# A change to a kernel

A Trainium2 kernel in raw Bass. Each change is traced through the code before it is run; then its result is given, and at the end why.

## The inputs

From the reference program:

~~~python
D_MODEL = 1024
BATCH = 1
SEQ = 256
DEPTH = 4
GRID_W = 64
CTX_LEN = 256
N_MIXERS = 3
EPS = 1e-6
NEG_INF = -1e30
ROPE_BASE = 10000.0
ADA_STD = 0.02
A_HEADS = 16
A_KV_HEADS = 4
A_HEAD_DIM = 64
A_WINDOW = 128
A_BLOCK = 128
A_WIDTH = A_HEADS * A_HEAD_DIM
A_KV_WIDTH = A_KV_HEADS * A_HEAD_DIM
A_IN = 2 * A_WIDTH + 2 * A_KV_WIDTH
B_HEADS = 8
B_NOPE = 128
B_ROPE = 64
B_VDIM = 128
B_Q_RANK = 256
B_KV_RANK = 128
B_BLOCK = 128
B_WIDTH = B_HEADS * B_VDIM
B_IN = B_Q_RANK + B_KV_RANK + B_ROPE + B_WIDTH
C_HEADS = 4
C_QK_DIM = 128
C_V_DIM = 256
C_QK_WIDTH = C_HEADS * C_QK_DIM
C_WIDTH = C_HEADS * C_V_DIM
C_CONV = 5
C_CHUNK = 128
C_IN = 2 * C_QK_WIDTH + 3 * C_WIDTH + 4 * C_HEADS
F_BIAS = 3.0
DEPTH_2 = 1
ATTN_HEADS = 8
ATTN_HD = 64
ATTN_WIDTH = ATTN_HEADS * ATTN_HD
DILATED_PATTERNS = ((128, 1), (512, 4), (2048, 16))
ATTN_BLOCK = 128
DN_HEADS = 4
DN_KD = 128
DN_VD = 128
DN_QK_WIDTH = DN_HEADS * DN_KD
DN_V_WIDTH = DN_HEADS * DN_VD
CONV_K = 4
DN_CHUNK = 64
def setup_inputs(seed=0):
    out = dict(first_inputs(seed))
    for name, value in second_inputs(seed + 1).items():
        if name != "x":
            out[name + "_2"] = value
    return out
def setup_inputs(seed=0):
    import zlib
    import numpy as np
    out = dict(_drawn_inputs(seed))
    spreads = {}
    factors = {'l0_sink': 8.0,
     'l1_g_qa': 3.266,
     'l3_sink': 8.0,
     'norm1_w_2': 4.444,
     'dt_bias_2': 4.01,
     'dn_norm_w_2': 7.798,
     'b_router_2': 64.0,
     'b1_2': 64.0,
     'b2_2': 64.0,
     'norm2_w_2': 8.0}
    for name, (base, spread) in spreads.items():
        noise = np.random.default_rng([zlib.crc32(name.encode()), seed]).standard_normal(out[name].shape)
        drawn = base * np.exp(spread * noise) if base else spread * noise
        out[name] = jnp.asarray(drawn.astype(out[name].dtype))
    for name, factor in factors.items():
        out[name] = (out[name] * factor).astype(out[name].dtype)
    return out
~~~

## The kernel

This version passes the check below. Parts that the changes do not touch are left out, as marked.

~~~python
from contextlib import ExitStack
import concourse.bass as bass
from concourse import mybir
F32 = mybir.dt.float32
I32 = mybir.dt.int32
U32 = mybir.dt.uint32
ALU = mybir.AluOpType
ACT = mybir.ActivationFunctionType
AX = mybir.AxisListType.X
P = 128
D = 1024
KT = D // P
LAT = 256
CTX = 256
TOK = LAT + CTX
TT = TOK // P
# ... lines 17 to 22 left out
        self.sem, self.base = sem, 0
    def at(self, n):
        return self.base + n
    def passed(self, n):
        self.base += n
class Chain:
    def __init__(self, sem):
        self.sem, self.n = sem, 0
# ... lines 31 to 33 left out
    def link(self, eng, ins):
        self.add(ins)
        eng.wait_ge(self.sem, self.n)
class WeightStream:
# ... lines 38 to 40 left out
    def add(self, name, w, cuts=None):
        self.first[name] = len(self.chunks)
        rows, cols = w.shape
# ... lines 44 to 101 left out
    at, n = {}, 0
    for k, v in tabs.items():
        at[k] = (n, n + v.shape[1])
        n += v.shape[1]
    return np.concatenate([np.asarray(v, np.float32) for v in tabs.values()], 1), at
# ... lines 107 to 115 left out
def layers_and_experts_kernel(nc, t, consts_at, out):
    ctx = ExitStack()
    with ctx:
        def sb(name, shape, dt=F32):
            return ctx.enter_context(nc.sbuf_tensor(name, shape, dt))
        def sem(name):
            return Signal(ctx.enter_context(nc.semaphore(name)))
        XT = sb("XT", [P, KT, TOK])
        HT = sb("HT", [P, KT, TOK])
        RING_N = SLOTS * KT * CH
        ARENA_N = 22656
        BIG = sb("BIG", [P, RING_N + ARENA_N])
        PW = sb("PW", [P, 4096])
        n_const = consts_at["partition"][1]
        CONST = sb("CONST", [P, n_const])
        COLS = sb("COLS", [P, 3, P])
# ... lines 132 to 145 left out
            def take(self, *shape):
                n = 1
                for s in shape:
                    n *= s
                v = BIG[:, RING_N + self.at:RING_N + self.at + n]
                self.at += n
                assert self.at <= ARENA_N, self.at
                names = "abcd"[:len(shape)]
                return v.rearrange(f"p ({' '.join(names)}) -> p {' '.join(names)}",
                                   **dict(zip(names, shape))) if len(shape) > 1 else v
        YT = BIG[:, RING_N:RING_N + KT * TOK].rearrange("p (k t) -> p k t", k=KT)
        SQ = BIG[:, RING_N + KT * TOK:RING_N + 2 * KT * TOK].rearrange("p (k t) -> p k t", k=KT)
        PS = ctx.enter_context(nc.psum_tensor("PS", [P, 8, 512], F32))
# ... lines 159 to 161 left out
        ident, ones = const("ident"), const("ones")
# ... lines 163 to 165 left out
        for r, rows in enumerate(VECTOR_ROWS):
            n = 0
            for name, k in rows:
                col_at[name] = (r, n, n + k)
                n += k
        def col(name):
            r, a, b = col_at[name]
            return COLS[:, r, a:b]
# ... lines 174 to 199 left out
        ws.add("w_in_2", t["w_in_2"][:, 1536:3072])
        for part in (slice(3584, 3592), slice(0, 1536), slice(3072, 3584)):
            ws.add("w_in_2_rest", t["w_in_2"][:, part])
        ws.add("w_out_2", t["w_out_2"])
        ws.first["end"] = len(ws.chunks)
        BESIDE = {0: [(0, 4), (0, 5)] + [(1, c) for c in range(6)], 1: [(2, c) for c in range(6)], 2: [(3, c) for c in range(6)] + [(4, c) for c in range(8, 12)],
                  3: [(4, c) for c in range(8)]}
        dve_chain = Chain(ctx.enter_context(nc.semaphore("dve_chain")))
        act_chain = Chain(ctx.enter_context(nc.semaphore("act_chain")))
        pool_chain = Chain(ctx.enter_context(nc.semaphore("pool_chain")))
        names = ("vectors_loaded first_loaded early_loaded0 early_loaded1 early_summed early_reduced tokens_loaded consts_loaded late_loaded transposed transposed_taken cond_ready squares_ready squares_added "
                 "square_sum_ready rms_ready inverse_ready rstd_ready scaled_ready tile_ready tile_taken rope_mixed rope_taken "
                 "scores_ready max_ready exp_ready scores_used probs_ready probs_turned turned_copied heads_ready "
                 "heads_taken rows_copied columns_ready columns_taken h_ready normed_ready residual_ready a_ready b_ready c_ready d_ready e_ready f_ready g_ready i_ready j_ready k_ready").split()
        S = {n: sem(n) for n in names}
        def at(name, n):
            return S[name].sem, S[name].at(n)
        def tile_signals(ends):
            said, n = [], 0
            for chunk in ends:
                n += chunk is None
                said.append(at("tile_ready", n) if chunk is None else (chunk_used.sem, chunk + 1))
            return said, n
        class Modulations:
            def __init__(self, job, rows, bank, sizes, early=0, places=None, before=0):
                self.job, self.rows, self.bank = job, rows, bank
# ... lines 226 to 236 left out
            def load(self, sp, j):
                l, c = self.job[j]
                if j >= 2:
                    sp.wait_ge(*at("early_summed", j - 1))
# ... lines 241 to 243 left out
            def sum_rows(self, dve, a, b):
                for x in range(a, b):
                    j, k = x // KT, x % KT
                    two = self.job[j][0] < 4
                    if k == 0:
                        dve.wait_ge(*at(f"early_loaded{j % 2}", 32 * (j // 2 + 1)))
                        if j >= 3:
                            dve.wait_ge(*at("early_reduced", j - 2))
                    for h in range(2) if two else [k % 2]:
# ... lines 253 to 259 left out
                        if k == KT - 1 and h == 1:
                            ins.then_inc(S["early_summed"].sem, 1)
# ... lines 262 to 264 left out
            def reduce(self, pe, j):
                pe.wait_ge(*at("early_summed", j + 1))
# ... lines 267 to 273 left out
                ins.then_inc(S["early_reduced"].sem, 1)
# ... lines 275 to 278 left out
            def multiply(self, pe, j):
                chunk, (b, m) = self.ring(j), self.place(j)
                ws.wait(pe, chunk)
                if m == 0 and b >= 1:
                    pe.wait_ge(*at("columns_taken", self.before + b))
# ... lines 284 to 291 left out
            def copy(self, act, b):
                if self.last(b) < self.early:
                    act.wait_ge(*at("early_reduced", self.early))
                else:
                    act.wait_ge(chunk_used.sem, self.ring(self.last(b)) + 1)
                nc.scalar.copy(self.rows, self.sums()).then_inc(S["rows_copied"].sem, 1)
# ... lines 298 to 305 left out
            def take(self, dve, b):
                dve.wait_ge(*at("columns_ready", self.before + b + 1))
                first, end = self.starts[b], self.starts[b + 1]
                turned = self.sums()[:, 0:12 * self.size(b)].rearrange("p (q h m s) -> p q m h s", q=2, h=2, m=self.size(b))
                j = first
                while j < end:
                    l, c = self.job[j]
                    n = 1
                    while j + n < end and self.job[j + n] == (l, c + n):
                        n += 1
                    s = slice(2, 3) if l == 4 else slice(0, 2)
                    bias = col("b_ada_2" if l == 4 else f"l{l}_b_ada")[:, 4 * c:4 * (c + n)].rearrange("p (m h q) -> p q m h", h=2, q=2)
                    dst = modulation(l)[:, 4 * c:4 * (c + n), :].rearrange("p (m h q) s -> p q m h s", h=2, q=2)
                    for q in range(2):
                        ins = nc.vector.tensor_tensor(dst[:, q], turned[:, q, j - first:j - first + n, :, s],
                                                      bias[:, q].unsqueeze(3).to_broadcast([P, n, 2, s.stop - s.start]), ALU.add)
                        if j + n < end or q == 0:
                            dve_chain.add(ins)
                    j += n
                ins.then_inc(S["columns_taken"].sem, 1)
# ... lines 326 to 339 left out
            def passed(self):
                for n in ("rows_copied", "columns_ready", "columns_taken"):
                    S[n].passed(self.batches)
                for n in ("early_summed", "early_reduced"):
                    S[n].passed(self.early)
                for n in ("early_loaded0", "early_loaded1"):
                    S[n].passed(16 * self.early)
# ... lines 347 to 351 left out
        LATENT, CONTEXT, ALL = slice(0, LAT), slice(LAT, TOK), slice(0, TOK)
        def square(act, k, tok, sq):
            nc.scalar.activation(sq[:, k, tok], XT[:, k, tok], ACT.Square).then_inc(S["squares_ready"].sem, 1)
        def sum_squares(pe, tok, sums, sq):
            for k in range(KT):
                pe.wait_ge(*at("squares_ready", k + 1))
                ins = nc.tensor.matmul(sums, ones, sq[:, k, tok], start=(k == 0), stop=(k == KT - 1))
            ins.then_inc(S["square_sum_ready"].sem, 1)
        def add_squares(pool, tok):
            for k in range(1, KT):
                pool.wait_ge(*at("squares_ready", k + 1))
# ... lines 363 to 365 left out
            ins.then_inc(S["squares_added"].sem, 1)
        def add_halves(dve, tok):
            dve.wait_ge(*at("squares_ready", KT))
            nc.vector.tensor_tensor(SQ[:, 0:4, tok], SQ[:, 0:4, tok], SQ[:, 4:KT, tok], ALU.add).then_inc(S["squares_added"].sem, 1)
        def sum_halves(pe, tok, sums):
            pe.wait_ge(*at("squares_added", 1))
            for k in range(4):
                ins = nc.tensor.matmul(sums, ones, SQ[:, k, tok], start=(k == 0), stop=(k == 3))
            ins.then_inc(S["square_sum_ready"].sem, 1)
        def sum_added(pe, tok, sums):
            pe.wait_ge(*at("squares_added", 1))
            nc.tensor.matmul(sums, ones, SQ[:, 0, tok], start=True, stop=True).then_inc(S["square_sum_ready"].sem, 1)
        def root(act, sums, tok, nth=0):
            act.wait_ge(*at("square_sum_ready", nth + 1))
            nc.scalar.activation(RMS[:, tok], sums, ACT.Sqrt, bias=const("eps"), scale=1.0 / D).then_inc(S["rms_ready"].sem, 1)
        def inverse(dve, tok, nth=0):
            dve.wait_ge(*at("rms_ready", nth + 1))
            dve_chain.link(dve, nc.vector.reciprocal(RSTD[:, tok], RMS[:, tok]))
        def residual(dve, tok):
            for k in range(KT):
                dve_chain.link(dve, nc.vector.tensor_tensor(YT[:, k, tok], YT[:, k, tok], RSTD[:, tok], ALU.mult))
                nc.vector.tensor_tensor(XT[:, k, tok], YT[:, k, tok], XT[:, k, tok], ALU.add).then_inc(S["residual_ready"].sem, 1)
        def norm_gain(dve, l, g_pre, streams, part=0, a=0, b=KT):
            m = modulation(l)[:, 3 * KT * part:, :]
            dve_chain.link(dve, nc.vector.scalar_tensor_tensor(GAIN[:, a:b, 0:streams], m[:, KT + a:KT + b, :], 1.0,
                                                               col(g_pre)[:, a:b].unsqueeze(2).to_broadcast([P, b - a, streams]),
                                                               ALU.add, ALU.mult))
        def norm_rows(dve, tok, rows=range(KT)):
            for k in rows:
                nc.vector.tensor_tensor(HT[:, k, tok], XT[:, k, tok], RSTD[:, tok], ALU.mult).then_inc(S["normed_ready"].sem, 1)
        def modulate_rows(act, l, s, tok, nth=0, part=0, rows=range(KT)):
            for k in rows:
# ... lines 398 to 400 left out
        def norm_vector(dve, l, g_pre, streams, part=0):
            norm_gain(dve, l, g_pre, streams, part)
            for tok in (LATENT, CONTEXT)[:streams]:
                norm_rows(dve, tok)
        def norm_scalar(act, l, streams, part=0):
            for s, tok in enumerate((LATENT, CONTEXT)[:streams]):
                modulate_rows(act, l, s, tok, nth=s, part=part)
        def context_vector(dve):
# ... lines 409 to 412 left out
            norm_rows(dve, CONTEXT)
        def context_scalar(act, l, evict=None):
            root(act, PS[:, 6, 0:LAT], CONTEXT)
            for k in range(KT):
                act.wait_ge(*at("residual_ready", k + 1))
                square(act, k, CONTEXT, SQ)
# ... lines 419 to 426 left out
        def first_tiles(pe, pending, tiles, product):
            if pending:
                nc.tensor.matmul(PS[:, 6, 0:LAT], ones, SQ[:, 0, CONTEXT], start=True, stop=True).then_inc(
                    S["square_sum_ready"].sem, 1)
            for s, tok in enumerate((LATENT, CONTEXT)):
# ... lines 432 to 442 left out
                            ins.then_inc(done[0], 1)
        def norm_passed(streams, pending=False):
            S["normed_ready"].passed(KT if pending else KT * streams)
            S["h_ready"].passed(KT if pending else KT * streams)
            if pending:
                S["residual_ready"].passed(KT)
                S["squares_ready"].passed(KT)
                S["squares_added"].passed(1)
# ... lines 451 to 467 stand in the diff
                sp.dma_start(BC[:], t["broadcast_row"].partition_broadcast(P)).then_inc(S["late_loaded"].sem, 16)
                sp.dma_start(CONST[:, early:], t["consts"][:, early:]).then_inc(S["late_loaded"].sem, 16)
            @block.gpsimd
            def _(pool):
                nc.gpsimd.memset(COND[:], 0.0).then_inc(S["a_ready"].sem, 1)
                pool_chain.link(pool, nc.gpsimd.memset(UNIT[:], 0.0))
# ... lines 474 to 499 stand in the diff
                    mods.multiply(pe, j)
                mods.turn(pe, 0)
            @block.scalar
# ... lines 503 to 536 stand in the diff
            tiles = [(s, m) for s in range(streams) for m in range(KT)]
            done, n_plain = tile_signals([first + m // 4 if s == streams - 1 and m % 4 == 3 else None for s, m in tiles])
            beside = streams == 2
            with nc.Block() as block:
                @block.sync
                def _(sp):
                    ws.load_until(sp, first + 2)
                @block.gpsimd
# ... lines 545 to 548 left out
                def _(pe):
                    def sum_tiles():
                        pe.wait_ge(*at("c_ready", 1))
                        nc.tensor.matmul(PS[:, 4, 0:LAT], ones, SQ[:, 0, LATENT], start=True, stop=True).then_inc(
                            S["square_sum_ready"].sem, 1)
                    for j, (s, m) in enumerate(tiles):
# ... lines 555 to 567 left out
                    if not beside:
                        sum_tiles()
                        sum_squares(pe, LATENT, PS[:, 5, 0:LAT], SQ)
                @block.scalar
                def _(act):
                    def squares():
                        for k in range(KT):
                            act.wait_ge(*at("residual_ready", k + 1))
                            square(act, k, LATENT, SQ)
                    act.wait_ge(*at("b_ready", 1))
                    for j, (s, m) in enumerate(tiles):
                        act.wait_ge(*done[j])
                        tok = slice(s * LAT, (s + 1) * LAT)
                        nc.scalar.activation(SQ[:, m, tok], PS[:, j % 4, 0:LAT], ACT.Square).then_inc(S["a_ready"].sem, 1)
# ... lines 582 to 585 left out
                        if (s, m) == (1, 2):
                            squares()
                        if (s, m) == (1, 4):
                            root(act, PS[:, 5, 0:LAT], LATENT, 1)
                        if (s, m) in ((1, 5), (1, 6)):
                            modulate_rows(act, l + 1, 0, LATENT, rows=range(4 * (m - 5), 4 * (m - 4)))
                    if not beside:
                        root(act, PS[:, 4, 0:LAT], LATENT)
                        squares()
                        root(act, PS[:, 5, 0:LAT], LATENT, 1)
                @block.vector
                def _(dve):
                    def sum_tiles(s):
# ... lines 599 to 604 left out
                        ins.then_inc(S["c_ready"].sem, 1)
# ... lines 606 to 632 left out
        def project_out_by_tokens(l, ot):
            first = ws.first[f"l{l}_w_out"]
            done, n_plain = tile_signals([first + m // 4 if m % 4 == 3 else None for m in range(KT)])
            with nc.Block() as block:
# ... lines 637 to 640 left out
                def _(pool):
                    for k in range(1, KT):
                        pool.wait_ge(*at("squares_ready", k + 1))
# ... lines 644 to 646 left out
                    ins.then_inc(S["squares_added"].sem, 1)
                @block.tensor
                def _(pe):
# ... lines 650 to 665 left out
                    pe.wait_ge(*at("squares_added", 1))
                    sum_by_tokens(3, HT[:, 0, CONTEXT])
                    pe.wait_ge(*at("c_ready", 1))
# ... lines 669 to 672 left out
                    sum_by_tokens(1, YT[:, 0, CONTEXT], YT[:, KT - 1, CONTEXT]).then_inc(S["square_sum_ready"].sem, 1)
                @block.scalar
                def _(act):
                    for k in range(KT):
                        nc.scalar.activation(HT[:, k, CONTEXT], XT[:, k, LATENT], ACT.Square).then_inc(S["squares_ready"].sem, 1)
                    act.wait_ge(*at("b_ready", 1))
                    for m in range(KT):
# ... lines 680 to 682 left out
                        nc.scalar.activation(SQ[:, m, CONTEXT], out_m, ACT.Square, scale=gate_m).then_inc(S["a_ready"].sem, 1)
# ... lines 684 to 686 left out
                def _(dve):
# ... lines 688 to 690 left out
                    for m in range(KT):
# ... lines 692 to 697 left out
                        nc.vector.tensor_tensor(YT[:, m, CONTEXT], YT[:, m, LATENT], XT[:, m, LATENT], ALU.mult).then_inc(S["d_ready"].sem, 1)
                        if 0 < m < KT - 1:
                            dve.wait_ge(*at("d_ready", m + 1))
                            ins = nc.vector.tensor_tensor(YT[:, 0, CONTEXT], YT[:, 0, CONTEXT], YT[:, m, CONTEXT], ALU.add)
                            if m == KT - 2:
                                ins.then_inc(S["c_ready"].sem, 1)
# ... lines 704 to 719 left out
        def attention(units, scale, score, value, mask_of, sink, gate, together=True, mods=None, parts=1):
# ... lines 721 to 734 left out
            with nc.Block() as block:
# ... lines 736 to 788 left out
                def _(act):
# ... lines 790 to 802 left out
                    def copies(i):
# ... lines 804 to 806 left out
                        for h in range(2):
                            act.wait_ge(*at("probs_turned", 2 * i + h + 1))
                            nc.scalar.copy(turned[:, i % 2, h, 0:n], PS[:, 4 + h, 0:n]).then_inc(S["turned_copied"].sem, 1)
# ... lines 810 to 880 left out
        def window_layer(i, need_ctx):
# ... lines 882 to 888 left out
            rows = a.take(256)
# ... lines 890 to 906 left out
            with nc.Block() as block:
# ... lines 908 to 929 left out
                def _(pe):
# ... lines 931 to 948 left out
                    else:
                        pe.wait_ge(*at("first_loaded", 16))
# ... lines 951 to 959 left out
                        pe.wait_ge(*at("late_loaded", 32))
                    for j, (kind, m, c, x, tok) in enumerate(tiles):
# ... lines 962 to 979 left out
                        if j in reduced_behind:
                            for x in range(2):
                                mods.reduce(pe, 2 * reduced_behind.index(j) + x)
                @block.scalar
                def _(act):
                    def rows_scalar(act, rows):
                        for k in rows:
                            for s, tok in enumerate((LATENT, CONTEXT)):
                                modulate_rows(act, i, s, tok, rows=[k])
                    def evict(j):
                        kind, m, c, x, tok = tiles[j]
                        act.wait_ge(*done[j])
                        if kind == "z" and m == 0 and not pending:
                            act.wait_ge(*at("early_summed", 2))
# ... lines 994 to 998 left out
                    else:
                        rows_scalar(act, range(4))
                        mods_high.copy(act, 0)
                        rows_scalar(act, range(4, KT))
                    for j in range(4 if pending else 0, len(tiles)):
                        evict(j)
                        if j == reduced_behind[-1]:
                            mods.copy(act, 0)
                @block.vector
                def _(dve):
                    if pending:
# ... lines 1010 to 1016 stand in the diff
                        norm_rows(dve, ALL, range(4, KT))
                        dve.wait_ge(*at("late_loaded", 32))
                    x = sums_beside[0]
                    mods.sum_rows(dve, 0, x)
                    for n, j in enumerate(roped):
                        kind, m, _, _, _ = tiles[j]
                        dve.wait_ge(*at("tile_taken", j + 1))
                        rope_turn(dve, (qt if kind == "q" else kt_)[:, m, :], n, tmp)
# ... lines 1025 to 1035 left out
            else:
                S["normed_ready"].passed(KT)
                S["h_ready"].passed(2 * KT)
                S["late_loaded"].passed(32)
                S["first_loaded"].passed(16)
# ... lines 1041 to 1067 left out
        def latent_layer():
            heads, nope, rot, rank_q, rank_kv = 8, 128, 64, 256, 128
            a = Arena()
            qn, qr, kn = a.take(heads, TOK), a.take(heads // 2, TOK), a.take(heads, TOK)
            kpe, v, zt = a.take(TOK), a.take(TT, heads * P), a.take(8, TOK)
            lowrank, sq, tmp = a.take(3, TOK), a.take(3, TOK), a.take(LAT)
# ... lines 1074 to 1087 left out
            with nc.Block() as block:
# ... lines 1089 to 1172 left out
                def _(act):
                    context_scalar(act, 1)
                    for j, (kind, m, c) in enumerate(tiles):
# ... lines 1176 to 1180 left out
                            nc.scalar.activation(sq[:, m, :], o, ACT.Square).then_inc(S["a_ready"].sem, 1)
                        if kind == "z" and m == 4:
# ... lines 1183 to 1185 left out
                            act.wait_ge(*at("early_summed", 2))
                        if (kind, m) in (("kn", 0), ("v", 0)):
                            act.wait_ge(*at("early_summed", 5 if kind == "kn" else 6))
                        if kind == "z" and m == 6:
                            act.wait_ge(*at("rstd_ready", 2))
                        if (kind, m) == ("qn", 0):
                            act.wait_ge(*at("early_summed", 4))
# ... lines 1193 to 1255 left out
        def memory_layer():
            H, DV = 4, 256
# ... lines 1258 to 1273 left out
            def take(*shape):
                n = 1
                for x in shape:
                    n *= x
                v = SM[:, small[0]:small[0] + n]
                small[0] += n
                names = "abcd"[:len(shape)]
                return v if len(shape) == 1 else v.rearrange(f"p ({' '.join(names)}) -> p {' '.join(names)}",
                                                             **dict(zip(names, shape)))
# ... lines 1283 to 1299 left out
            with nc.Block() as block:
# ... lines 1301 to 1322 left out
                    nc.gpsimd.memset(raw[:, :, :, LAT + 2:LAT + 4], 0.0).then_inc(S["a_ready"].sem, 1)
                    nc.gpsimd.memset(va[:, :, :, DV:DV + 1], 1.0)
                @block.tensor
                def _(pe):
# ... lines 1327 to 1354 left out
                    pe.wait_ge(*at("columns_taken", 1))
                    pe.wait_ge(*at("c_ready", 4))
# ... lines 1357 to 1367 left out
                def _(act):
                    context_scalar(act, 2)
                    for j, (kind, m, c) in enumerate(tiles):
                        act.wait_ge(*done[j])
                        o = PS[:, j if j < 6 else j % 4, :]
                        if kind == "g":
                            nc.scalar.copy(quarters, o).then_inc(S["e_ready"].sem, 1)
# ... lines 1375 to 1388 left out
                    for n in range(TT):
                        act.wait_ge(*at("transposed", n + 1))
                        nc.scalar.copy(ktok[:, n, :, :], PS[:, 4 + n, :].rearrange("p (h d) -> p h d", h=H)).then_inc(
                            S["d_ready"].sem, 1)
                @block.vector
                def _(dve):
# ... lines 1395 to 1410 left out
                    for m in range(4, 8):
                        dve.wait_ge(*at("scaled_ready", m + 1))
                        nc.vector.tensor_scalar(qk[:, m, :], qk[:, m, :], P ** -0.5, None, ALU.mult).then_inc(S["c_ready"].sem, 1)
# ... lines 1414 to 1437 left out
            with nc.Block() as block:
# ... lines 1439 to 1442 left out
                def _(pe):
# ... lines 1444 to 1449 left out
                    nc.tensor.matmul(PS[:, 0, 32:64], ones, f, start=True, stop=True).then_inc(S["c_ready"].sem, 1)
# ... lines 1451 to 1466 left out
                def _(act):
                    act.wait_ge(*at("a_ready", 1))
                    act_chain.add(nc.scalar.activation(flat(ex), flat(t1), ACT.Exp, scale=-1.0))
                    act.wait_ge(act_chain.sem, act_chain.n)
# ... lines 1471 to 1484 left out
                def _(dve):
                    ig, fg = gates[:, :, :, 0, :], gates[:, :, :, 1, :]
                    tt, ts = nc.vector.tensor_tensor, nc.vector.tensor_scalar
                    nc.vector.scalar_tensor_tensor(t1, fg, -1.0, fg, ALU.mult, ALU.max).then_inc(S["a_ready"].sem, 1)
# ... lines 1489 to 1491 left out
                    dve.wait_ge(*at("c_ready", 1))
# ... lines 1493 to 1557 left out
            with nc.Block() as block:
# ... lines 1559 to 1562 left out
                def _(pe):
# ... lines 1564 to 1578 left out
                    for i, (j, d, h) in enumerate(units):
# ... lines 1580 to 1582 left out
                        if j < 3:
                            s = upto(i, "state")
                            pe.wait_ge(*at("b_ready", s + 1))
                            if s >= 1:
                                pe.wait_ge(*at("c_ready", s))
# ... lines 1588 to 1603 left out
                        nc.tensor.transpose(PS[:, 6, 0:P], sq[:, i % 2, :], ident).then_inc(S["probs_turned"].sem, 1)
# ... lines 1605 to 1608 left out
                def _(act):
# ... lines 1610 to 1617 left out
                    for i, (j, d, h) in enumerate(units):
# ... lines 1619 to 1621 left out
                        if j < 3:
# ... lines 1623 to 1626 left out
                            nc.scalar.activation(added, PS[:, 2, 0:DV + 1], ACT.Copy, scale=flat(gain)[:, c:c + 1]).then_inc(
                                S["c_ready"].sem, 1)
# ... lines 1629 to 1690 left out
                                                       accum_out=flat(rs)[:, c:c + 1]).then_inc(S["a_ready"].sem, 1)
# ... lines 1692 to 1725 left out
            squares = PW[:].rearrange("p (n h v) -> p n h v", n=TT, h=H)
# ... lines 1727 to 1736 left out
                        nc.vector.tensor_tensor(x, x, og[:, n, :], ALU.mult).then_inc(S["a_ready"].sem, 1)
# ... lines 1738 to 1762 left out
                        square_piece(3, h, squares[:, 3, h, :]).then_inc(S["squares_ready"].sem, 1)
# ... lines 1764 to 1769 left out
                            nc.scalar.activation(gated(n, h), gated(n, h), ACT.Copy, scale=rr[:, c:c + 1]).then_inc(S["c_ready"].sem, 1)
# ... lines 1771 to 1805 left out
        def hybrid_mixer():
            H = 4
# ... lines 1808 to 1816 left out
            def take(*shape):
                n = 1
                for x in shape:
                    n *= x
                v = SM[:, small[0]:small[0] + n]
                small[0] += n
                names = "abcd"[:len(shape)]
                return v if len(shape) == 1 else v.rearrange(f"p ({' '.join(names)}) -> p {' '.join(names)}",
                                                             **dict(zip(names, shape)))
# ... lines 1826 to 1855 left out
                    nc.gpsimd.memset(raw[:, :, 0:3], 0.0).then_inc(S["a_ready"].sem, 1)
# ... lines 1857 to 1893 left out
                                S["square_sum_ready"].sem, 1)
# ... lines 1895 to 1913 left out
                        S["rms_ready"].sem, 1)
                    act.wait_ge(*at("f_ready", 1))
                    nc.scalar.activation(token_root[:, 2:4], token_square, ACT.Sqrt, bias=const("eps"), scale=1.0 / D).then_inc(
                        S["rms_ready"].sem, 1)
# ... lines 1918 to 1934 left out
                                nc.scalar.activation(sq8[:, k, :], qkv[:, k, :], ACT.Square).then_inc(S["squares_ready"].sem, 1)
# ... lines 1936 to 2004 left out
                    nc.vector.scalar_tensor_tensor(t1, x1, -1.0, x1, ALU.mult, ALU.max).then_inc(S["c_ready"].sem, 1)
# ... lines 2006 to 2030 left out
                    nc.tensor.matmul(PS[:, 0, 8:16], ones, flat(g), start=True, stop=True).then_inc(S["a_ready"].sem, 1)
# ... lines 2032 to 2040 left out
                    ins.then_inc(S["c_ready"].sem, 1)
# ... lines 2042 to 2124 left out
                                                ALU.mult).then_inc(S["a_ready"].sem, 1)
# ... lines 2126 to 2169 left out
                            nc.scalar.copy(y[:, 4 * n:4 * n + 4, :], bank4(n)).then_inc(S["c_ready"].sem, 1)
# ... lines 2171 to 2194 left out
            with nc.Block() as block:
# ... lines 2196 to 2199 left out
                    ins.then_inc(S["a_ready"].sem, 1)
# ... lines 2201 to 2228 left out
                def _(act):
                    nc.scalar.activation(rr[:, 0:1], ones[:, 0:1], ACT.Sqrt)
                    act.wait_ge(*at("a_ready", 1))
                    nc.scalar.copy(s_, bank4(0)).then_inc(S["c_ready"].sem, 1)
# ... lines 2233 to 2235 left out
                    for n in range(2):
                        if n == 1:
                            act.wait_ge(*at("j_ready", 1))
                        for p in range(4 * n, 4 * n + 4 - n):
                            nc.scalar.activation(y[:, p, :], o_[:, p, :], ACT.Square, accum_out=rs[:, p:p + 1]).then_inc(
                                S["squares_ready"].sem, 1)
# ... lines 2242 to 2244 left out
                def _(dve):
# ... lines 2246 to 2250 left out
                    def invert(n, squared):
                        half = rs[:, 4 * n:4 * n + 4]
                        dve.wait_ge(*at("squares_ready", squared))
# ... lines 2254 to 2288 left out
        def routed_experts():
# ... lines 2290 to 2292 left out
            bias_landed = ctx.enter_context(nc.semaphore("expert_bias_landed"))
            rest = [12 * 2048 + KT * E]
            def take(buf, at, *shape):
                n = 1
                for x in shape:
                    n *= x
                v = buf[:, at[0]:at[0] + n]
                at[0] += n
                names = "abcd"[:len(shape)]
                return v if len(shape) == 1 else v.rearrange(f"p ({' '.join(names)}) -> p {' '.join(names)}",
                                                             **dict(zip(names, shape)))
# ... lines 2304 to 2314 left out
            norm_rows = take(BIG, rest, D)
# ... lines 2316 to 2341 left out
            used = ctx.enter_context(nc.semaphore("expert_chunk_used"))
            steps = ctx.enter_context(nc.semaphore("block_steps"))
            loop = {n: ctx.enter_context(nc.semaphore(n)) for n in (
# ... lines 2345 to 2349 left out
            out_rows, squares = htok, take(PW, [0], 4, 512)
            square_sums, sums, rms, rstd = take(SM, sm, 4), take(SM, sm, 2), take(SM, sm, 2), take(SM, sm, 2)
            ending = {n: ctx.enter_context(nc.semaphore(n)) for n in (
# ... lines 2353 to 2355 left out
            with nc.Block() as block:
# ... lines 2357 to 2360 left out
                def _(sp):
                    ws.load_until(sp, first + 2)
                    sp.dma_start(w_router, t["w_router_2"].rearrange("(k p) e -> p k e", p=P)).then_inc(S["tokens_loaded"].sem, 16)
# ... lines 2364 to 2370 left out
                    sp.dma_start(bias2[0:E, :], t["b2_2"]).then_inc(S["late_loaded"].sem, 16)
                    sp.dma_start(norm_rows, t["final_norm_w_2"].partition_broadcast(P)).then_inc(S["late_loaded"].sem, 16)
# ... lines 2373 to 2396 left out
                def _(act):
# ... lines 2398 to 2400 left out
                    act.wait_ge(*at("square_sum_ready", 1))
                    nc.scalar.activation(token_rms, PS[:, 4:6, 0], ACT.Sqrt, bias=const("eps"), scale=1.0 / D).then_inc(S["rms_ready"].sem, 1)
                    modulate_rows(act, 4, 0, LATENT, part=1, rows=range(6))
                    act.wait_ge(*at("scores_ready", 1))
                    nc.scalar.copy(scores_by[0:E, :], PS[0:E, 7, 0:LAT]).then_inc(S["e_ready"].sem, 1)
                    for n in range(4):
                        act.wait_ge(*at("transposed", n + 1))
                        nc.scalar.copy(htok[:, n // 2, n % 2 * 512:n % 2 * 512 + 512], PS[:, token_bank[n], :]).then_inc(
                            S["d_ready"].sem, 1)
                    def copy_gains(g):
                        act.wait_ge(*at("transposed", 6 - g))
                        nc.scalar.copy(gain_split[64 * g:64 * g + 64, :], PS[64 * g:64 * g + 64, 7, :])
                        nc.scalar.copy(gain_rows[:, g * 512:g * 512 + 512], PS[:, 7, :]).then_inc(loop["gains_copied"], 1)
                    def copy_gathered(i):
                        act.wait_ge(loop["gathered"], i + 1)
                        nc.scalar.copy(xg, PS[:, 6, :]).then_inc(loop["gathered_copied"], 1)
                    def copy_turned(i):
                        act.wait_ge(loop["gather_turned"], i + 1)
                        nc.scalar.copy(xt, PS[:, 6, :].rearrange("p (j g s) -> p j g s", j=4, g=2)).then_inc(loop["xt_copied"], 1)
# ... lines 2420 to 2425 left out
                    def one_block(i):
# ... lines 2427 to 2430 left out
                        nc.scalar.copy(at_, PS[:, 7, :].rearrange("p (j g s) -> p j g s", j=4, g=2)).then_inc(loop["act_copied"], 1)
                        copy_turned(i + 1)
                    act.wait_ge(loop["gates_turned"], 1)
                    nc.scalar.copy(gates_by[0:E + 2 * K, :], PS[0:E + 2 * K, 7, 0:LAT]).then_inc(loop["gates_copied"], 1)
# ... lines 2435 to 2437 left out
                    def square_half(bank):
                        nc.scalar.activation(squares[:, bank, :], PS[:, bank, :], ACT.Square, accum_out=square_sums[:, bank:bank + 1]).then_inc(
                            ending["half_summed"], 1)
                    def root_of_tile(n):
                        act.wait_ge(ending["tile_summed"], n + 1)
                        nc.scalar.activation(rms[:, n:n + 1], sums[:, n:n + 1], ACT.Sqrt, bias=const("eps"), scale=1.0 / D).then_inc(
# ... lines 2444 to 2461 left out
                def _(pe):
# ... lines 2463 to 2471 left out
                    for k in range(KT):
                        pe.wait_ge(*at("squares_ready", k + 1))
# ... lines 2474 to 2476 left out
                    ins.then_inc(S["square_sum_ready"].sem, 1)
# ... lines 2478 to 2483 left out
                    pe.wait_ge(*at("tokens_loaded", 16))
# ... lines 2485 to 2495 left out
                    ins.then_inc(S["c_ready"].sem, 1)
# ... lines 2497 to 2506 left out
                    nc.tensor.matmul(PS[:, 6, E:2 * E], const("before"), sel[:, 0, :], start=True, stop=True)
                    nc.tensor.matmul(PS[:, 6, 2 * E:3 * E], const("before"), sel[:, 1, :], start=True, stop=False)
                    nc.tensor.matmul(PS[:, 6, 2 * E:3 * E], ones, sel[:, 0, :], start=False, stop=True).then_inc(S["b_ready"].sem, 1)
# ... lines 2510 to 2585 left out
                    def sort_and_plan(c):
                        if c == 0:
                            pe.wait_ge(loop["ranked"], 1)
                            pe.wait_ge(loop["gains_copied"], 1)
                            nc.tensor.matmul(PS[:, 7, 2 * P:2 * P + 2 * E], ones[0:E, :], flat(later[0:E, :, :]), start=True, stop=True).then_inc(
                                loop["order_ready"], 1)
                        if c == 1:
                            pe.wait_ge(loop["plan_ready"], 1)
                            nc.tensor.transpose(PS[0:5, 7, 0:P], plan_by, ident).then_inc(loop["plan_turned"], 1)
# ... lines 2595 to 2641 left out
                def _(dve):
                    norm_gain(dve, 4, "norm2_w_2", 1, part=1)
                    for m in range(KT):
                        dve.wait_ge(*done[m])
                        nc.vector.scalar_tensor_tensor(XT[:, m, 0:LAT], PS[:, m, 0:LAT], modulation(4)[:, 2 * KT + m, :],
                                                       XT[:, m, 0:LAT], ALU.mult, ALU.add).then_inc(S["residual_ready"].sem, 1)
                    dve.wait_ge(*at("rms_ready", 1))
                    nc.vector.reciprocal(token_rstd, token_rms).then_inc(S["inverse_ready"].sem, 1)
                    def link(ins):
                        dve_chain.link(dve, ins)
# ... lines 2652 to 2657 left out
                    for k in range(KT):
                        if k == 0:
                            dve.wait_ge(*at("rstd_ready", 1))
                        if k < 6:
                            tt(HT[:, k, LATENT], XT[:, k, LATENT], PS[:, 6, 0:LAT], ALU.mult).then_inc(S["normed_ready"].sem, 1)
# ... lines 2663 to 2666 left out
                    dve.wait_ge(*at("c_ready", 1))
# ... lines 2668 to 2793 left out
                    dve.wait_ge(*at("late_loaded", 32))
# ... lines 2795 to 2805 left out
                    def weigh(bank):
                        nc.vector.tensor_tensor(out_rows[:, bank // 2, bank % 2 * 512:bank % 2 * 512 + 512], PS[:, bank, :],
                                                norm_rows[:, bank % 2 * 512:bank % 2 * 512 + 512], ALU.mult).then_inc(ending["half_weighed"], 1)
# ... lines 2809 to 2837 left out
            S["squares_ready"].passed(KT)
            for n in ("square_sum_ready", "rms_ready", "inverse_ready"):
# ... lines 2840 to 2842 left out
            for n, k in (("transposed", 6), ("d_ready", 4), ("scores_ready", 1), ("a_ready", 1), ("b_ready", 1), ("c_ready", 1), ("e_ready", 1),
                         ("tokens_loaded", 16)):
                S[n].passed(k)
            S["rstd_ready"].passed(1)
            S["late_loaded"].passed(32)
        routed_experts()
_OUTS = [((1, 256, 1024), "float32")]
def kernel(**inputs):
    import numpy as _np
    import concourse.bacc as _bacc
    from concourse import mybir as _mybir
    from concourse.bass_utils import run_bass_kernel_spmd as _run
    nc = _bacc.Bacc("TRN2", target_bir_lowering=False, num_devices=1)
    arrays, aps = {}, {}
    def give(name, a):
        arrays[f"in_{name}"] = a
        aps[name] = nc.dram_tensor(f"in_{name}", a.shape, _mybir.dt.from_np(a.dtype), kind="ExternalInput").ap()
# ... lines 2860 to 2871 stand in the diff
        give(name, a)
    table, at = constant_tables()
    give("consts", table)
    shape, dtype = _OUTS[0]
    out = nc.dram_tensor("out_0", shape, _mybir.dt.from_np(_np.dtype(dtype)), kind="ExternalOutput").ap()
    layers_and_experts_kernel(nc, aps, at, out)
    r = _run(nc, [arrays], core_ids=[0])
    return r.results[0]["out_0"]
~~~

## The check

Each version is built for the chip and then run in the instruction-level simulator with its race detector on. The run must end, and the outputs must be finite and agree with the reference within bounds. A version can fail by a data race, a semaphore race, a deadlock, NaN or inf, wrong values, a read of memory that it has not written, or a refusal by the build. The simulator fills memory that was never written with NaN and refuses most reads of bytes that still belong to an earlier tile.

## Change 1, to the kernel above

~~~diff
--- before.py
+++ after.py
@@ -451,17 +451,18 @@
                 S["square_sum_ready"].passed(2)
                 S["rms_ready"].passed(2)
         arena = Arena()
-        tok0, _, vec_rows = arena.take(TT, D), arena.take(KT * TOK), arena.take(3, P)
+        arena.take(2 * KT * TOK)
         early = consts_at["eps"][1]
         mods = Modulations([(0, 0), (0, 2)], arena.take(256), 7, [2])
+        by_act, by_dve, in_order = [0, 1, 4, 5], [2, 3, 6, 7], [0, 2, 1, 3, 4, 6, 5, 7]
         w_first = BIG[:, RING_N + ARENA_N - KT * CH:].rearrange("p (k n) -> p k n", k=KT)
         with nc.Block() as block:
             @block.sync
             def _(sp):
+                sp.dma_start(XT[:, 0:4, :], t["token_columns"][:, 0:4, :]).then_inc(S["tokens_loaded"].sem, 16)
                 sp.dma_start(CONST[:, 0:early], t["consts"][:, 0:early]).then_inc(S["consts_loaded"].sem, 16)
-                sp.dma_start(tok0[:, 0:2, :], t["x"].rearrange("o (a p) d -> p (o a) d", p=P)).then_inc(S["tokens_loaded"].sem, 16)
-                sp.dma_start(tok0[:, 2:4, :], t["ctx"].rearrange("o (a p) d -> p (o a) d", p=P)).then_inc(S["tokens_loaded"].sem, 16)
-                sp.dma_start(vec_rows, t["vector_rows"].rearrange("r p n -> p r n")).then_inc(S["vectors_loaded"].sem, 16)
+                sp.dma_start(COLS[:], t["vector_columns"]).then_inc(S["vectors_loaded"].sem, 16)
+                sp.dma_start(XT[:, 4:KT, :], t["token_columns"][:, 4:KT, :]).then_inc(S["tokens_loaded"].sem, 16)
                 ws.load_until(sp, 2 - SLOTS)
                 sp.dma_start(w_first, t["l0_w_in"][:, 0:CH].rearrange("(k p) n -> p k n", p=P)).then_inc(S["first_loaded"].sem, 16)
                 ws.load_until(sp, 1)
@@ -474,26 +475,13 @@
                 pool_chain.add(nc.gpsimd.memset(UNIT[:, 31:32], 1.0))
             @block.tensor
             def _(pe):
-                def sum_row(k):
-                    pe.wait_ge(*at("squares_ready", k + 1))
-                    return nc.tensor.matmul(PS[:, 6, :], ones, SQ[:, k, :], start=(k == 0), stop=(k == KT - 1))
                 pe.wait_ge(*at("consts_loaded", 16))
-                pe.wait_ge(*at("tokens_loaded", 32))
-                for k in range(KT):
-                    if k >= 6:
-                        pe.wait_ge(*at("transposed_taken", k - 5))
-                    for a in range(TT):
-                        ins = nc.tensor.transpose(PS[:, k % 6, a * P:(a + 1) * P], tok0[:, a, k * P:(k + 1) * P], ident)
-                    ins.then_inc(S["transposed"].sem, 1)
-                    if k == 1:
-                        pe.wait_ge(*at("vectors_loaded", 16))
-                        for r in range(3):
-                            ins = nc.tensor.transpose(PS[:, 7, r * P:(r + 1) * P], vec_rows[:, r, :], ident)
-                        ins.then_inc(S["c_ready"].sem, 1)
-                    if k >= 3:
-                        sum_row(k - 3)
-                for k in range(KT - 3, KT):
-                    ins = sum_row(k)
+                for n, k in enumerate(in_order):
+                    if k in by_act:
+                        pe.wait_ge(*at("squares_ready", by_act.index(k) + 1))
+                    else:
+                        pe.wait_ge(*at("squares_added", by_dve.index(k) + 1))
+                    ins = nc.tensor.matmul(PS[:, 6, :], ones, SQ[:, k, :], start=(n == 0), stop=(n == KT - 1))
                 ins.then_inc(S["square_sum_ready"].sem, 1)
                 pe.wait_ge(*at("cond_ready", 1))
                 for j in range(len(mods.job)):
@@ -503,34 +491,33 @@
             def _(act):
                 def squares(rows):
                     for k in rows:
-                        act.wait_ge(*at("transposed_taken", k + 1))
+                        act.wait_ge(*at("tokens_loaded", 16 * (k // 4 + 1)))
                         square(act, k, ALL, SQ)
-                squares(range(2))
-                act.wait_ge(*at("c_ready", 1))
-                act_chain.link(act, nc.scalar.copy(COLS[:], PS[:, 7, 0:3 * P].rearrange("p (r n) -> p r n", r=3)))
-                squares(range(2, KT))
+                squares(by_act[0:2])
+                act.wait_ge(*at("vectors_loaded", 16))
                 act.wait_ge(*at("a_ready", 1))
                 for n, name in enumerate(("c", "c_ctx", "c_2")):
                     ins = nc.scalar.activation(COND[:, :, 27 + n], col(name), ACT.Silu)
                 ins.then_inc(S["cond_ready"].sem, 1)
+                squares(by_act[2:4])
                 root(act, PS[:, 6, :], ALL)
                 mods.copy(act, 0)
             @block.vector
             def _(dve):
-                for k in range(KT):
-                    dve.wait_ge(*at("transposed", k + 1))
-                    nc.vector.tensor_copy(XT[:, k, :], PS[:, k % 6, :]).then_inc(S["transposed_taken"].sem, 1)
+                for k in by_dve:
+                    dve.wait_ge(*at("tokens_loaded", 16 * (k // 4 + 1)))
+                    nc.vector.tensor_tensor(SQ[:, k, :], XT[:, k, :], XT[:, k, :], ALU.mult).then_inc(S["squares_added"].sem, 1)
                 inverse(dve, ALL)
-                dve.wait_ge(*at("cond_ready", 1))
+                norm_rows(dve, ALL, range(4))
+                dve.wait_ge(*at("vectors_loaded", 16))
                 mods.take(dve, 0)
         S["consts_loaded"].passed(16)
         S["tokens_loaded"].passed(32)
         S["vectors_loaded"].passed(16)
-        S["transposed"].passed(KT)
-        S["transposed_taken"].passed(KT)
-        for n in ("cond_ready", "a_ready", "c_ready", "square_sum_ready", "rms_ready"):
+        for n in ("cond_ready", "a_ready", "square_sum_ready", "rms_ready"):
             S[n].passed(1)
-        S["squares_ready"].passed(KT)
+        S["squares_ready"].passed(4)
+        S["squares_added"].passed(4)
         mods.passed()
         def project_out(l, ot, streams):
             first = ws.first[f"l{l}_w_out"]
@@ -1010,7 +997,6 @@
                         context_vector(dve)
                     else:
                         norm_gain(dve, i, f"l{i}_g_pre", 2, a=0, b=4)
-                        norm_rows(dve, ALL, range(4))
                         mods_high.take(dve, 0)
                         dve.wait_ge(*at("columns_taken", 1))
                         norm_gain(dve, i, f"l{i}_g_pre", 2, a=4, b=KT)
@@ -2860,12 +2846,15 @@
     inputs = {name: _np.ascontiguousarray(a) for name, a in inputs.items()}
     packed = {name for r in VECTOR_ROWS for name, _ in r} | {name for name, _ in BROADCAST}
     rows = [_np.concatenate([inputs[name].reshape(k, P) for name, k in r]) for r in VECTOR_ROWS]
-    give("vector_rows", _np.stack([_np.concatenate([r, _np.zeros((P - len(r), P), r.dtype)]) for r in rows]))
+    rows = _np.stack([_np.concatenate([r, _np.zeros((P - len(r), P), r.dtype)]) for r in rows])
+    give("vector_columns", _np.ascontiguousarray(rows.transpose(2, 0, 1)))
+    tokens = _np.concatenate([inputs["x"][0], inputs["ctx"][0]])
+    give("token_columns", _np.ascontiguousarray(tokens.T.reshape(KT, P, TOK).transpose(1, 0, 2)))
     give("broadcast_row", _np.concatenate([inputs[name].reshape(-1) for name, _ in BROADCAST]))
     gate_up = inputs["b1_2"].reshape(32, 2, 2, 512).transpose(0, 2, 1, 3).reshape(32, 2, 1024)
     give("b1_rows", _np.repeat(gate_up, 2, axis=1).reshape(32, 16, 256))
     for name, a in inputs.items():
-        if name in packed or name == "b1_2":
+        if name in packed or name in ("b1_2", "x", "ctx"):
             continue
         if name.endswith("_2") and a.ndim > 1:
             a = a.reshape(a.shape[1:])
~~~

### Trace

1. The diff, hunk by hunk.
 - First block, setup: `tok0` and `vec_rows` go; `arena.take(2 * KT * TOK)` reserves 8192 columns; `by_act`, `by_dve` and `in_order` appear.
 - SP: two DMAs fill `XT[:, 0:4, :]` and `XT[:, 4:KT, :]`, both on `tokens_loaded`; one DMA fills `COLS` on `vectors_loaded`.
 - PE: the transposes go (banks 0-5 and 7); eight matmuls into bank 6 wait on `squares_ready` or `squares_added`.
 - ACT: squares of rows 0, 1, 4, 5; the copy to `COLS` goes; new waits on `tokens_loaded` and `vectors_loaded`.
 - DVE: squares of rows 2, 3, 6, 7 into `SQ`; `norm_rows(dve, ALL, range(4))` moves here; `cond_ready` is replaced by `vectors_loaded`.
 - Counts: `squares_ready` and `squares_added` pass 4; `transposed`, `transposed_taken` and `c_ready` lose their passes.
 - Window layer: `norm_rows(dve, ALL, range(4))` is removed.
 - Host: `vector_columns` and `token_columns` are given; `x` and `ctx` are no longer given.

2. Arena. `tok0` was 4*1024 = 4096 columns, the unnamed take was 8*512 = 4096, and `vec_rows` was 384. The new reservation is 8192, so `mods` rows start 384 columns earlier, directly after `SQ`, which covers columns 4096 to 8191. Growth is negative and there is no overlap with `SQ`. `w_first` remains at the arena's end.

3. Host layout. `tokens` is [512, 1024]; `.T.reshape(8, 128, 512).transpose(1, 0, 2)` gives [128, 8, 512], so element (p, k, t) is token t, feature 128k+p. The old transpose of `tok0[:, a, k*P:(k+1)*P]` gave the same. `rows` is [3, 128, 128], and `transpose(2, 0, 1)` gives (p, r, n) = rows[r, n, p], the old transposed form. Both DMA shapes match. The printed lines show no further use of `t["x"]` or `t["ctx"]`; left-out lines cannot be checked.

4. Is every matmul wait paired? `in_order` begins with k=0, which needs `squares_ready` 1; k=2 needs `squares_added` 1; k=1 needs `squares_ready` 2. In the middle, k=4 needs `squares_ready` 3 and k=6 needs `squares_added` 3. The last, k=7, needs `squares_added` 4. Each producer emits rows in its own list order, and four increments match each `passed(4)`. Start is set at n=0 and stop at n=7. The accumulation is sound.

5. Does ACT or PE wait in a cycle? ACT does rows 0 and 1, waits for `vectors_loaded` and `a_ready`, gives `cond_ready`, then does rows 4 and 5. PE waits for all squares and then `cond_ready`. `root` waits for `square_sum_ready`, which follows PE's `consts_loaded` wait, so `const("eps")` is covered as well. No cycle appears.

6. Column readers. `COLS` has a single DMA on `vectors_loaded`, and ACT and DVE each wait for 16 before `col(...)`. That replaces the removed copy and its `act_chain.link` correctly. Bank 7 now has no earlier reader to wait for, so `mods` may use it.

7. Token waits. SP issues, without a wait between them, `XT[:, 0:4, :]` with `.then_inc(S["tokens_loaded"].sem, 16)` and later `XT[:, 4:KT, :]` with the same semaphore. ACT and DVE wait `16 * (k // 4 + 1)`: 16 for rows 0-3, 32 for rows 4-7. Can 16 be met by anything other than the first DMA? The Trainium skill, in its DMA page, says that a DMA counts its semaphore up by one for each participating engine, that completion is not FIFO per issuing engine, and that two DMAs in flight on one semaphore can fill the count before the first has landed. Both transfers have 128 partitions and so k=16. For example, 15 engines of the first plus one early engine of the second already make 16, with a share of rows 0-3 missing.

8. Does the third DMA between them order anything? The `COLS` load and `CONST` load lie between the two token loads on SP, but issue order gives no completion order, and SP never waits for `tokens_loaded`. Before the change the only wait was `pe.wait_ge(*at("tokens_loaded", 32))`, the sum of both, which is unambiguous. The other printed pairs, such as `late_loaded`, are also awaited at 32. The wait for 16 is thus one that different increments can meet, and it guards the reads of `XT[:, 0, :]` by ACT and `XT[:, 2, :]` by DVE. The wait for 32 is sound.

9. Moved `norm_rows`. In the first block it follows `inverse`, whose `dve_chain.link` orders `RSTD` before its reads. Are rows 0-3 of `XT` present? Only under the step 7 wait for 16, but `inverse` also follows `rms_ready`, which follows all squares and hence the waits for 32, so this later read is covered. Four `normed_ready` increments now occur before the window block and four after it; the total of 8 still matches `S["normed_ready"].passed(KT)`.

10. What else did the old position order? In the window layer DVE ran `norm_gain(..., a=0, b=4)`, then `norm_rows(dve, ALL, range(4))`. The latter's `normed_ready` increments told ACT that `GAIN[:, 0:4]` was written too. Now the count is 4 before the block starts. ACT begins with `rows_scalar(act, range(4))`, calling `modulate_rows`. The body of `modulate_rows` is left out, but its role and `norm_vector`/`norm_scalar` indicate a wait on `normed_ready` and a read of `GAIN`. `norm_gain` signals only `dve_chain`, on which the printed ACT lines do not wait. If so, ACT may read `GAIN` while or before DVE writes it: a second likely fault, later in the program, resting partly on an unseen body.

11. Remaining points. `tensor_tensor` on DVE has two SBUF inputs, the same `XT` slice, starting at the same partition, which is legal. `mods.take` needs `columns_ready` and `vectors_loaded`; both are present.

12. Weighing. The `tokens_loaded` wait for 16 is met at the first compute instructions of ACT and DVE, its lines are fully printed, and the DMA rule names this exact pattern. The `GAIN` ordering loss comes in the next block and would be a data race. The forecast is a semaphore race on `tokens_loaded`, met first, with the unordered `GAIN` read behind it.

Verdict before the run: it fails with a semaphore race (chance of passing: 4 in 100).

### Result

The version failed with a semaphore race.

~~~text
SemaphoreRace: DVE (I-149) waits for semaphore $113 tokens_loaded >= 16, which can be met by SP (I-52) (incremented it to 16) and also by SP (I-55) (incremented it to 32): on hardware the wait may pass after either.
~~~

## Trying a fix

Step 7 found it: I-52 and I-55, the two XT loads, share `tokens_loaded`, so DVE I-149's wait for 16 is ambiguous. Each load needs its own semaphore, on ACT too. Step 10's likely `GAIN` race is mended by moving its first half before the block boundary.

~~~diff
--- before.py
+++ after.py
@@ -208,5 +208,5 @@
         act_chain = Chain(ctx.enter_context(nc.semaphore("act_chain")))
         pool_chain = Chain(ctx.enter_context(nc.semaphore("pool_chain")))
-        names = ("vectors_loaded first_loaded early_loaded0 early_loaded1 early_summed early_reduced tokens_loaded consts_loaded late_loaded transposed transposed_taken cond_ready squares_ready squares_added "
+        names = ("vectors_loaded first_loaded early_loaded0 early_loaded1 early_summed early_reduced tokens_loaded more_tokens_loaded consts_loaded late_loaded transposed transposed_taken cond_ready squares_ready squares_added "
                  "square_sum_ready rms_ready inverse_ready rstd_ready scaled_ready tile_ready tile_taken rope_mixed rope_taken "
                  "scores_ready max_ready exp_ready scores_used probs_ready probs_turned turned_copied heads_ready "
@@ -463,5 +463,5 @@
                 sp.dma_start(CONST[:, 0:early], t["consts"][:, 0:early]).then_inc(S["consts_loaded"].sem, 16)
                 sp.dma_start(COLS[:], t["vector_columns"]).then_inc(S["vectors_loaded"].sem, 16)
-                sp.dma_start(XT[:, 4:KT, :], t["token_columns"][:, 4:KT, :]).then_inc(S["tokens_loaded"].sem, 16)
+                sp.dma_start(XT[:, 4:KT, :], t["token_columns"][:, 4:KT, :]).then_inc(S["more_tokens_loaded"].sem, 16)
                 ws.load_until(sp, 2 - SLOTS)
                 sp.dma_start(w_first, t["l0_w_in"][:, 0:CH].rearrange("(k p) n -> p k n", p=P)).then_inc(S["first_loaded"].sem, 16)
@@ -492,5 +492,5 @@
                 def squares(rows):
                     for k in rows:
-                        act.wait_ge(*at("tokens_loaded", 16 * (k // 4 + 1)))
+                        act.wait_ge(*at("tokens_loaded" if k < 4 else "more_tokens_loaded", 16))
                         square(act, k, ALL, SQ)
                 squares(by_act[0:2])
@@ -506,5 +506,5 @@
             def _(dve):
                 for k in by_dve:
-                    dve.wait_ge(*at("tokens_loaded", 16 * (k // 4 + 1)))
+                    dve.wait_ge(*at("tokens_loaded" if k < 4 else "more_tokens_loaded", 16))
                     nc.vector.tensor_tensor(SQ[:, k, :], XT[:, k, :], XT[:, k, :], ALU.mult).then_inc(S["squares_added"].sem, 1)
                 inverse(dve, ALL)
@@ -512,6 +512,9 @@
                 dve.wait_ge(*at("vectors_loaded", 16))
                 mods.take(dve, 0)
+                dve.wait_ge(*at("columns_taken", 1))
+                norm_gain(dve, 0, "l0_g_pre", 2, a=0, b=4)
         S["consts_loaded"].passed(16)
-        S["tokens_loaded"].passed(32)
+        S["tokens_loaded"].passed(16)
+        S["more_tokens_loaded"].passed(16)
         S["vectors_loaded"].passed(16)
         for n in ("cond_ready", "a_ready", "square_sum_ready", "rms_ready"):
@@ -997,5 +1000,4 @@
                         context_vector(dve)
                     else:
-                        norm_gain(dve, i, f"l{i}_g_pre", 2, a=0, b=4)
                         mods_high.take(dve, 0)
                         dve.wait_ge(*at("columns_taken", 1))
~~~

Each token wait now counts one DMA, and both signals pass 16. The first `GAIN` half is written after `columns_taken` reaches 1, from the columns of jobs (0, 0) and (0, 2), and `dve_chain.link` finishes it before the block ends. The new risks are one more semaphore and left-out uses of `GAIN` or the block boundary. The later expert wait adjusts through its base. A pass is likely. Chance of passing: 84 in 100.

The patched version passed the check.

The run confirms the patched version in the simulator; a chip was not tried. Separate semaphores cure the token race and keep both loads in flight, for one more semaphore. The `GAIN` hunk rests on the left-out `modulate_rows`, and no run tested it alone. "from the columns of jobs (0, 0) and (0, 2)" is wrong: `m[:, KT + a:KT + b, :]` with `a=0, b=4` reads columns 8 to 11, which only job (0, 2) fills.

## Why change 1 failed

The deciding rule is in the Trainium skill's DMA page: a DMA's semaphore rises as each engine finishes, so while several DMAs are in flight on it, a partial count does not show that a given one of them has landed; their full sum does. Before the change, PE waited for 32, the sum of both token loads. The same page reports stale data read under such a shared semaphore on trn2; on this kernel that is not run.

The trace in hindsight. The forecast was right. Step 7 decided it. Step 9 has a slip: the other four `normed_ready` increments come from `norm_rows(dve, ALL, range(4, KT))` inside the window block, not after it; its total of 8 holds. Step 8's "the only wait" holds for this pair of loads; the later `tokens_loaded` wait for 16 in `routed_experts` comes after the first block's `passed`. Step 10's second fault rests on the left-out body of `modulate_rows`. The message neither confirms nor refutes it. The patched version does not have it in that form, since `norm_gain(dve, 0, "l0_g_pre", 2, a=0, b=4)` now runs in the first block, after a wait on `columns_taken`. Whether the failing version would have raced on `GAIN` is not run.

To carry over. When a change splits one wait for the sum of two DMAs into earlier waits for partial counts, check whether both DMAs are in flight on the same semaphore. If they are, only the full sum is a safe wait. An earlier reader can be given a separate semaphore, or the second DMA can be issued only after a wait for the first one's full count.
